# A change to a kernel

A Trainium2 kernel in raw Bass. Each change is traced through the code before it is run; then its result is given, and at the end why.

## The inputs

From the reference program:

~~~python
D_MODEL = 1024
BATCH = 1
SEQ = 128
DEPTH = 2
DEC_BATCH = 1
DEC_SEQ = 128
PAST_LEN = 128
GRID_W = 64
ROPE_BASE = 10000.0
NORM_EPS = 1e-6
QBLK = 128
GLA_HEADS = 4
GLA_DK = 32
GLA_DV = 64
GLA_GATE_RANK = 16
GLA_GATE_NORM = 16.0
GLA_CHUNK = 64
MLA_HEADS = 4
MLA_Q_RANK = 256
MLA_KV_RANK = 128
MLA_NOPE = 64
MLA_ROPE = 32
MLA_DV = 64
RET_HEADS = 4
RET_DK = 64
RET_DV = 64
RET_CHUNK = 64
GQA_HEADS = 4
GQA_KV_HEADS = 2
GQA_HD = 64
WINDOW = 128
WBLK = 128
MIX_W = GLA_HEADS * GLA_DV + MLA_HEADS * MLA_DV + RET_HEADS * RET_DV + GQA_HEADS * GQA_HD
IN_SPLITS = (
    GLA_HEADS * GLA_DK, GLA_HEADS * GLA_DK, GLA_HEADS * GLA_DV, GLA_HEADS * GLA_DV, GLA_GATE_RANK, GLA_GATE_RANK,
    MLA_Q_RANK, MLA_KV_RANK, MLA_ROPE,
    RET_HEADS * RET_DK, RET_HEADS * RET_DK, RET_HEADS * RET_DV, RET_HEADS * RET_DV,
    GQA_HEADS * GQA_HD, GQA_KV_HEADS * GQA_HD, GQA_KV_HEADS * GQA_HD,
)
IN_WIDTH = sum(IN_SPLITS)
D_FF = 2816
N_EXPERTS = 8
TOP_K = 2
~~~

The reference program's inputs, by name, type and shape:

~~~text
x_prompt: float32 [1, 128, 1024]
x_sample: float32 [1, 128, 1024]
state_gla: float32 [1, 2, 2, 4, 32, 64]
state_ret: float32 [1, 2, 2, 4, 64, 64]
cache_mla_ckv: float32 [1, 2, 128, 128]
cache_mla_krope: float32 [1, 2, 128, 32]
cache_gqa_k: float32 [1, 2, 2, 128, 64]
cache_gqa_v: float32 [1, 2, 2, 128, 64]
c: float32 [1, 1024]
c_ctx: float32 [1024]
norm1_g: float32 [2, 1024]
norm2_g: float32 [2, 1024]
final_norm_g: float32 [1024]
w_mod: float32 [2, 1024, 6144]
b_mod: float32 [2, 6144]
w_in: float32 [2, 1024, 2752]
w_out: float32 [2, 1024, 1024]
gla_gate_w: float32 [2, 2, 16, 128]
gla_gate_b: float32 [2, 2, 128]
mla_q_norm_g: float32 [2, 256]
mla_w_q_up: float32 [2, 256, 384]
mla_kv_norm_g: float32 [2, 128]
mla_w_kv_up: float32 [2, 128, 512]
ret_decay: float32 [2, 2, 4]
gqa_sink: float32 [2, 4]
ffn_w_gate: float32 [1, 1024, 2816]
ffn_w_up: float32 [1, 1024, 2816]
ffn_w_down: float32 [1, 2816, 1024]
moe_router: float32 [1, 1024, 8]
moe_w_gate: float32 [1, 8, 1024, 3584]
moe_w_up: float32 [1, 8, 1024, 3584]
moe_w_down: float32 [1, 8, 3584, 1024]
~~~

## The kernel

This version passes the check below. Parts that the changes do not touch are left out, as marked.

~~~python
import itertools
from contextlib import ExitStack
import numpy as np
import concourse.bass as bass
from concourse import mybir
F32 = mybir.dt.float32
U32 = mybir.dt.uint32
I32 = mybir.dt.int32
ALU = mybir.AluOpType
ACT = mybir.ActivationFunctionType
AX = mybir.AxisListType.X
P = 128
NS = 2
EPS = 1e-6
GRID_W, ROPE_BASE = 64, 10000.0
GLA_GATE_NORM = 16.0
LEVELS = 7
# ... lines 18 to 20 left out
_at = 0
for _name, _w in WIDTHS:
    COL[_name] = (_at, _at + _w)
# ... lines 24 to 30 stand in the diff
    CCOL[_name] = (_at, _at + _w)
    _at += _w
N_CONST = _at
N_FIXED = CCOL["masks"][0] + 2 * 2048
# ... lines 35 to 38 left out
TILES = 3
CAP = 32 * TILES
FEW = 64
def constant_table():
    t = np.arange(P)
    out = np.zeros((P, N_CONST), np.float32)
    def put(name, a):
        lo, hi = CCOL[name]
        out[:, lo:hi] = np.asarray(a, np.float32).reshape(P, hi - lo)
    put("ident", np.eye(P))
    masks = []
    u, i = t[:, None], t[None, :]
    for level in range(LEVELS):
        half = 64 >> level
        block = t // (2 * half)
        second = (t % (2 * half)) >= half
        masks.append((block[:, None] == block[None, :]) & (second[:, None] != second[None, :]))
    put("masks", np.stack(masks, 1))
    put("scan", np.stack([u > i, u < i, u <= i, u >= i], 1) / GLA_GATE_NORM)
    put("dist", np.stack([np.maximum(i - u, 0), np.maximum(u - i, 0)], 1))
    put("pos", np.stack([P - 1 - t, t, t + 1, P - t], 1))
    rows, cols = (t // GRID_W).astype(np.float32), (t % GRID_W).astype(np.float32)
    for d in (64, 32):
        quarter = d // 4
        inv = np.power(np.float32(ROPE_BASE), -np.arange(quarter, dtype=np.float32) / np.float32(quarter))
        ang = np.concatenate([rows[:, None] * inv, cols[:, None] * inv], axis=1).astype(np.float32)
# ... lines 65 to 70 stand in the diff
    L = io["w_in"].shape[0]
    KT = D // P
    D_FF = io["ffn_w_gate"].shape[-1]
    E, D_FFE = io["moe_w_gate"].shape[1], io["moe_w_gate"].shape[-1]
# ... lines 75 to 81 left out
    UNITS = D_FFE // 512
    MOE_PAGES = 6 * UNITS
    MOE_TILES = UNITS * TILES
    assert FEW == CAP - 32 and MOE_PAGES % MOE_SLOTS == 0 and MOE_TILES % 3 == 0
    pages = []
    def mod_pages(layer, third):
        return [("mod_bias", layer, third, 0)] + [("mod", layer, third, kt) for kt in range(KT)]
# ... lines 89 to 107 left out
    with ExitStack() as ctx:
        def sb(name, shape, dt=F32):
            return ctx.enter_context(nc.sbuf_tensor(name, shape, dt))
        def sem(name):
            return ctx.enter_context(nc.semaphore(name))
# ... lines 113 to 132 left out
        hT = sb("hT", [P, KT, NS * P])
        row = sb("row", [P, NS, D])
        mixed = sb("mixed", [P, 768])
# ... lines 136 to 142 left out
        ones32 = sb("ones32", [1, 32])
        pick = sb("pick", [P, NS, P])
        stat = sb("stat", [P, 160])
        half_neg = sb("half_neg", [P, 4])
# ... lines 147 to 159 left out
        ctx_ckv = sb("ctx_ckv", [P, P])
        ctx_kr = sb("ctx_kr", [P, 32])
        ctx_k = sb("ctx_k", [P, 2, 64])
# ... lines 163 to 172 stand in the diff
        route_i = sb("route_i", [P, NS, 8], U32)
        slot_f = sb("slot_f", [P, 4, 4])
        slot_w = sb("slot_w", [P, 4], I32)
        slot_r = sb("slot_r", [P, 4], I32)
        ps = ctx.enter_context(nc.psum_tensor("ps", [P, 8, 512], F32))
        def cut(buf, at, *shape):
            n = int(np.prod(shape))
# ... lines 180 to 185 left out
        def take(at, *shape):
            return cut(scratch, at, *shape)
# ... lines 188 to 196 left out
        o_ss = [stat[:, 64 + 8 * k:68 + 8 * k] for k in range(4)]
        o_rs = [stat[:, 68 + 8 * k:72 + 8 * k] for k in range(4)]
        r_qT = [take(3840, H, P), cut(area, 1664, H, P)]
        r_kT = [take(4352, H, P), cut(area, 2176, H, P)]
        r_att = [take(4864, H, P), cut(area, 2688, H, P)]
        r_kd = take(2048, 2, 256)
        rope_t = [row[:, 0, 256 * k:256 * k + 256] for k in range(4)]
        g_st = row[:, 1, 0:512].rearrange("p (d n) -> p d n", d=2)
        r_st = row[:, 1, 512:1024].rearrange("p (a n) -> p a n", a=2 * H)
        a_q = [take(0, H, 96), cut(area, 0, H, 96)]
        a_k = [take(384, 1, H, 96), cut(area, 384, 2, H, 96)]
        a_v = [take(768, 1, H, 64), cut(area, 1152, 2, H, 64)]
        a_qT = [take(1024, H, P), cut(area, 1664, H, P)]
        a_kT = [take(1536, 1, H, P), cut(area, 2176, 2, H, P)]
        a_p = [take(2048, H, P), cut(area, 3200, H, 256)]
        a_pT = [take(2560, 1, H, P), cut(area, 4224, 2, H, P)]
        m_q, m_ckv = [take(3072, 256), cut(area, 5248, 256)], [take(3328, P), cut(area, 5504, P)]
        m_qT = [take(3456, 3, P), cut(area, 5632, 4, P)]
        m_ss, m_vs, m_rs = stat[:, 96:100], stat[:, 100:104], stat[:, 104:108]
        def a_stat(s, k):
            return stat[:, 112 + 24 * s + 4 * k:116 + 24 * s + 4 * k]
# ... lines 218 to 224 stand in the diff
        e_hid = take(2048 + KT * CAP + 384, 2, TILES, P)
        e_hidT = take(2048 + KT * CAP + 384 + 768, 4, CAP)
        e_y = take(2048 + KT * CAP + 384 + 768 + 384, D)
        e_rows = o_scratch[0:CAP].rearrange("p a n -> p (a n)")
        slot_in, slot_out = (io[name].rearrange("(r d) -> r d", d=D) for name in ("slot_in", "slot_out"))
        NO_SLOT = E * CAP
        sel = mixed[:, 0:NS * P].rearrange("p (s n) -> p s n", s=NS)[:, :, 0:CAP]
        sel_w = mixed[:, 256:256 + NS * P].rearrange("p (s n) -> p s n", s=NS)
        sel_wT = mixed[:, 512:512 + NS * P].rearrange("p (s n) -> p s n", s=NS)
        s_sg, s_hid = e_h.rearrange("p k n -> p (k n)")[:, 0:256], e_hid.rearrange("p a b c -> p (a b c)")[:, 0:256]
        def c(name):
            lo, hi = CCOL[name]
            return const[:, lo:hi]
# ... lines 238 to 242 left out
        ident = c("ident")
        masks = c("masks").rearrange("p (l t) -> p l t", l=LEVELS)
        scan = c("scan").rearrange("p (l t) -> p l t", l=4)
        dist = c("dist").rearrange("p (l t) -> p l t", l=2)
        def last(v, n):
            return v.unsqueeze(2).to_broadcast([v.shape[0], v.shape[1], n])
        def mid(v, n):
            return v.unsqueeze(1).to_broadcast([v.shape[0], n, v.shape[1]])
# ... lines 251 to 253 left out
        const_in, x_in, params_in, final_g_in = sem("const_in"), sem("x_in"), sem("params_in"), sem("final_g_in")
        const_set = sem("const_set")
# ... lines 256 to 285 left out
            sem("a_p_turned"), sem("a_p0_kept"), sem("a_p1_kept"), sem("a_out"), sem("a_mixed"))
        mix_turned, mix_kept_act, x_mixed = sem("mix_turned"), sem("mix_kept_act"), sem("x_mixed")
        logits_done, route_top, route_exp, route_ready = (sem("logits_done"), sem("route_top"), sem("route_exp"),
# ... lines 289 to 296 stand in the diff
        hid_turned, hidT_ready, y_copied_act, y_copied_dve, scatter_done, y_added = (
            sem("hid_turned"), sem("hidT_ready"), sem("y_copied_act"), sem("y_copied_dve"), sem("scatter_done"),
            sem("y_added"))
# ... lines 300 to 338 left out
        def _(sp):
            def source(key):
                kind, layer, i, kt = key
# ... lines 342 to 364 left out
            def wait_used(key):
                kind, layer, i, kt = key
                if kind == "mod_bias":
                    sp.wait_ge(mod_bias_used, 3 * layer + i + 1)
                elif kind == "mod":
                    sp.wait_ge(mod_used, KT * (3 * layer + i) + kt + 1)
# ... lines 371 to 437 left out
            with spill_if_any(sp):
                with sp.Fori(0, E) as e:
                    count = sp.value_load(moe_count[0:1, bass.ds(e, 1)], min_val=0, max_val=NS * P)
                    with sp.If(count > CAP):
                        for u in range(SPILL_UNITS):
                            sp.wait_ge(spill_down, e * SPILL_BLOCKS + max(1, 1 + FF * (u - 1)))
                            for k, kind in enumerate(("gate", "up", "down")):
# ... lines 445 to 451 left out
            for s, name in enumerate(("y_prompt", "y_sample")):
                sp.wait_ge(final_ready, s + 1)
                sp.dma_start(io[name][0], row[:, s, :]).then_inc(finished, 16)
            sp.wait_ge(finished, 32)
        @block.gpsimd
        def _(pool):
            g = nc.gpsimd
            steps = [0]
            def link(ins):
                steps[0] += 1
                ins.then_inc(pool_step, 1)
                pool.wait_ge(pool_step, steps[0])
# ... lines 464 to 466 left out
            table = CCOL["scan"][0]
            pool.dma_start(x[:, 0, :], io["x_prompt"][0]).then_inc(x_in, 16)
# ... lines 469 to 475 stand in the diff
                with nc.allow_non_contiguous_dma(reason="vectors of one number per partition"):
                    for k, name in enumerate(("norm1_g", "norm2_g")):
                        pool.dma_start(gT[:, k, :], io[name][layer].rearrange("(k p) -> p k", p=P)).then_inc(gains_in, 16)
                pool.dma_start(decay[:], io["ret_decay"][layer:layer + 1].rearrange("l d h -> l (d h)").to_broadcast([P, 2 * H]))\
                    .then_inc(gains_in, 16)
            def rstd(m):
                for s in range(NS):
                    pool.wait_ge(var_ready, NS * m + s + 1)
                    g.tensor_tensor(stat[:, 4 + s:5 + s], stat[:, 2 + s:3 + s], half_neg[:, 0:1],
                                    ALU.pow).then_inc(rstd_ready, 1)
            def load_params(layer):
                def ld(dst, src):
                    pool.dma_start(dst, src).then_inc(params_in, 16)
                with nc.allow_non_contiguous_dma(reason="vectors of one number per partition"):
                    ld(q_g[:], io["mla_q_norm_g"][layer].rearrange("(k p) -> p k", p=P))
                ld(kv_g[:], io["mla_kv_norm_g"][layer:layer + 1, :].to_broadcast([P, P]))
# ... lines 492 to 496 left out
                ld(sink[:], io["gqa_sink"][layer:layer + 1, :].to_broadcast([P, H]))
# ... lines 498 to 505 left out
            def rope(v, n, d):
                x1, x2 = v[:, :, 0:d // 2], v[:, :, d // 2:d]
                cos, sin = mid(c(f"cos{d}"), n), mid(c(f"sin{d}"), n)
# ... lines 509 to 513 left out
                link(g.tensor_tensor(x1, ta, tb, ALU.subtract))
                return g.tensor_tensor(x2, tc, td, ALU.add)
            load_gains(0)
# ... lines 517 to 523 stand in the diff
                    pool.wait_ge(stored, 16 * stores_per_layer * layer)
                    load_gains(layer)
                    load_params(layer)
# ... lines 527 to 529 left out
                def o_power(k):
                    pool.wait_ge(o_var, k + 1)
                    g.tensor_tensor(o_rs[k % 4], o_ss[k % 4], half_neg[:], ALU.pow).then_inc(o_rstd, 1)
# ... lines 533 to 535 left out
                g.tensor_tensor(m_rs, m_vs, half_neg[:], ALU.pow).then_inc(m_rstd, 1)
# ... lines 537 to 561 left out
                if layer == 0:
                    for j in range(E):
                        pool.dma_start(io["slot_in"][j * CAP * D:(j + 1) * CAP * D].rearrange("(p n) -> p n", p=P), mixed[:])\
                            .then_inc(slots_zeroed, 16)
                    pool.dma_start(io["slot_out"][(E - 1) * CAP * D:E * CAP * D].rearrange("(p n) -> p n", p=P), mixed[:])\
                        .then_inc(slots_zeroed, 16)
                    pool.dma_start(slot_out[NO_SLOT:NO_SLOT + 1, 0:768], mixed[0:1, :]).then_inc(slots_zeroed, 16)
                    pool.dma_start(slot_out[NO_SLOT:NO_SLOT + 1, 768:D], mixed[0:1, 0:D - 768]).then_inc(slots_zeroed, 16)
                rstd(2 * layer + 1)
            pool.wait_ge(x_mixed, 2 * L - 1)
            pool.dma_start(final_g, io["final_norm_g"].rearrange("(a d) -> a d", a=1).to_broadcast([P, D]))\
# ... lines 573 to 580 stand in the diff
                                         row[:, s, :], None).then_inc(slots_in, 16)
            pool.wait_ge(slots_in, 64)
            for e in range(1, E):
                if e > 1:
                    pool.wait_ge(gather_done, e)
                pool.dma_start(e_rows, slot_in[e * CAP:(e + 1) * CAP, :]).then_inc(rows_in, 16)
                pool.wait_ge(y_copied_act, e + 1)
                pool.wait_ge(y_copied_dve, e + 1)
                pool.dma_start(slot_out[(e - 1) * CAP:e * CAP, :], e_y[0:CAP, :]).then_inc(y_stored, 16)
            pool.wait_ge(y_stored, 16 * (E - 1))
            pool.wait_ge(gather_done, 1)
            for s in range(NS):
                for k, to in enumerate((f_y, row)):
                    g.indirect_dma_start(to[:, s, :], None, slot_out,
                                         bass.IndirectOffsetOnAxis(ap=slot_r[:, 2 * s + k:2 * s + k + 1].bitcast(U32), axis=0))\
# ... lines 596 to 599 left out
        def _(pe):
            mm, turn = nc.tensor.matmul, nc.tensor.transpose
            def mod_steps(i, lo, hi):
                layer, third = i // 3, i % 3
                for step in range(lo, hi):
                    if step == 0:
                        if i:
                            pe.wait_ge(mod_kept, i)
                        key, left = ("mod_bias", layer, third, 0), ones32[:]
# ... lines 609 to 662 left out
            def gla_gates(layer):
                pe.wait_ge(params_in, 16 * (N_PARAMS * (layer + 1) + 1))
# ... lines 665 to 695 left out
            def gla_out(layer, s):
# ... lines 697 to 706 left out
                if s == 1:
                    for d in range(2):
                        ins = mm(ps[:, 3, 0:256], g_x[:, 7 + 8 * d, :], s0_gla[:, d, :], start=False, stop=(d == 1),
                                 skip_group_check=True)
# ... lines 711 to 829 left out
            def mixers_one(layer):
                m1 = 3 * layer + 1
# ... lines 832 to 906 left out
            def out_project(layer):
# ... lines 908 to 911 left out
                for i in range(KT // 2):
# ... lines 913 to 915 left out
                    for s in range(NS):
                        for half in range(2):
                            for k in range(2):
                                kt = 2 * i + k
# ... lines 920 to 930 left out
            def down(dp, k, hid, blk, n_blocks, done):
                dv = dp.rearrange("p (b n) -> p b n", b=2)
                for s in range(NS):
                    for half in range(2):
                        ins = mm(ps[:, 2 * s + half, :], hid[:, P * s:P * s + P],
# ... lines 936 to 955 left out
            def route():
                pe.wait_ge(params_in, 16 * (N_PARAMS * L + 1))
# ... lines 958 to 988 stand in the diff
                for kt in range(KT):
                    ins = turn(ps[:, 2 + kt // 4, P * (kt % 4):P * (kt % 4) + CAP], e_rows[:, P * kt:P * kt + P],
                               ident[0:CAP, 0:CAP])
                ins.then_inc(gather_done, 1)
            def scatter(s):
                for half in range(2):
                    ins = mm(ps[:, 2 + 2 * s + half, :], sel_wT[:, s, :], e_y[:, HALF * half:HALF * half + HALF],
                             start=True, stop=True)
                ins.then_inc(scatter_done, 1)
            def experts():
# ... lines 999 to 1001 left out
                def gate_up_pair(u, kt, g):
                    j, k = 6 * u + 2 * (kt // (KT // 2)), kt % (KT // 2)
                    a, b = moe_at[j % MOE_SLOTS], moe_at[(j + 1) % MOE_SLOTS]
                    off = 512 * k + P * g
                    first = arena[:, a + off:a + off + 1]
                    return bass.AP(tensor=first.tensor, offset=first.offset, ap=[list(first.ap[0]), [b - a, 2], [1, P]])
                def tile_gate_up(e, u, t, tiles):
                    i = TILES * u + t
                    pe.wait_ge(hid_ready, e * MOE_TILES + (DENSE_BLOCKS + i - 2))
                    for kt in range(KT):
                        for g in range(4):
                            ins = mm(ps[32 * g:32 * g + 32, 4 + i % 3, 0:256], e_h[:, kt, 32 * t:32 * t + 32],
                                     gate_up_pair(u, kt, g), start=(kt == 0), stop=(kt == KT - 1))
# ... lines 1015 to 1020 left out
                def unit_down(e, u, tiles):
# ... lines 1022 to 1024 left out
                    for g in range(4):
                        at = moe_at[(6 * u + 4 + g // 2) % MOE_SLOTS] + D * (g % 2)
                        first, final = u == 0 and g == 0, u == UNITS - 1 and g == 3
                        for t in range(tiles):
                            for q in range(4):
                                ins = mm(y_part(q, t), e_hidT[:, g, 32 * t:32 * t + 32],
                                         arena[:, at + QUARTER * q:at + QUARTER * q + QUARTER],
                                         start=(first and t % 2 == 0), stop=(final and t in (1, 2)),
                                         skip_group_check=True)
# ... lines 1034 to 1067 left out
            def spill():
                pe.wait_ge(y_added, 2)
                with spill_if_any(pe):
                    pe.sem_inc(spill_down, 1)
                    pe.sem_inc(spill_gu, 1)
                    with pe.Fori(0, E) as e:
                        count = pe.value_load(moe_count[0:1, bass.ds(e, 1)], min_val=0, max_val=NS * P)
                        with pe.If(count > CAP):
# ... lines 1076 to 1083 left out
                                pe.wait_ge(spill_hid, e * SPILL_BLOCKS + (blk + 2))
                                down(arena[:, at + 2 * PAGE:at + 3 * PAGE], k, s_hid, blk, SPILL_BLOCKS, spill_down)
                        with pe.Else():
# ... lines 1087 to 1093 stand in the diff
                    mod_steps(0, 0, KT + 1)
                    pe.wait_ge(const_in, 16)
                    mod_turn(0)
# ... lines 1097 to 1111 left out
        def _(act):
            a_ = nc.scalar
            steps = [0]
            def link(ins):
                steps[0] += 1
                ins.then_inc(act_step, 1)
                act.wait_ge(act_step, steps[0])
            def keep_hidden_turned(n, tiles):
                act.wait_ge(hid_turned, n)
                a_.copy(e_hidT[:, :, 0:32 * tiles].rearrange("p g (t n) -> p t g n", t=tiles),
# ... lines 1122 to 1140 left out
            def norm_squares(m, between=None):
                for s in range(NS):
# ... lines 1143 to 1148 left out
                    a_.activation(row[:, s, :], x[:, s, :], ACT.Square, accum_out=stat[:, s:s + 1]).then_inc(sq_ready, 1)
# ... lines 1150 to 1165 left out
            def gla_decays(layer, s):
                act.wait_ge(sums_done, NS * layer + s + 1)
                a_.copy(run_sums, ps[:, 3 + s, 0:3 * P]).then_inc(runs_kept, 1)
# ... lines 1169 to 1173 left out
            def mixers_one(layer):
# ... lines 1175 to 1192 left out
                a_.copy(g_st.rearrange("p l t -> p (l t)"), ps[:, 4, :]).then_inc(g_state_kept, 1)
# ... lines 1194 to 1201 left out
            def mixers_two(layer):
                n = NS * layer
                keep_mod_rows(3 * layer + 1)
                for s in range(NS):
                    act.wait_ge(r_turned, n + s + 1)
                    a_.copy(r_qT[s][0:64].rearrange("p l t -> p (l t)"), ps[0:64, 3 * s, :]).then_inc(r_q_kept, 1)
                keep_mod(3 * layer + 1)
                act.wait_ge(r_out_done, n + 1)
                a_.copy(r_st[0:64].rearrange("p l t -> p (l t)"), ps[0:64, 1, :]).then_inc(r_state_kept, 1)
                for s in range(NS):
                    o_square(4 * layer + 2 + s)
                    act.wait_ge(m_q_done, n + s + 1)
                    a_.copy(a_q[s].rearrange("p h d -> p (h d)"), ps[:, 3 * s, 0:384]).then_inc(m_q_kept, 1)
                for kind in range(2):
                    dk, scale = ((96, 96 ** -0.5), (64, 64 ** -0.5))[kind]
                    for s in range(NS):
                        act.wait_ge(a_turned, 4 * layer + 2 * kind + s + 1)
                        a_.copy(a_qT[s][0:dk].rearrange("p l t -> p (l t)"), ps[0:dk, 3 * s, :]).then_inc(a_q_kept, 1)
# ... lines 1220 to 1233 left out
                    for s in range(NS):
                        act.wait_ge(a_p_turned, 4 * layer + 2 * kind + s + 1)
                        a_.copy(a_pT[s][:, 0].rearrange("p l t -> p (l t)"), ps[:, 3 * s + 2, :]).then_inc(a_p0_kept, 1)
# ... lines 1237 to 1244 left out
            a_.activation(cond[:], cond_raw[:].rearrange("p s k -> p k s").unsqueeze(2).to_broadcast([P, KT, 16, NS]), ACT.Silu).then_inc(cond_ready, 1)
            for layer in range(L):
                norm_squares(2 * layer)
                if layer == 0:
                    act.wait_ge(const_set, 1)
# ... lines 1250 to 1271 left out
                if layer % 2 == 0:
                    for blk in range(DENSE_BLOCKS):
                        act.wait_ge(gu_done, blk + 1)
                        if blk >= 2:
# ... lines 1276 to 1285 stand in the diff
                    def expert(e, tiles):
                        for u in range(UNITS):
                            for t in range(tiles):
# ... lines 1289 to 1302 left out
                        for t in range(tiles):
                            for q in range(2):
                                ins = a_.copy(y_row_part(q, t), y_part(q, t))
# ... lines 1306 to 1327 left out
        def _(dve):
            v = nc.vector
            steps = [0]
            def link(ins):
                steps[0] += 1
                ins.then_inc(dve_step, 1)
                dve.wait_ge(dve_step, steps[0])
            def norm_rows(m):
# ... lines 1336 to 1339 left out
                for s in range(NS):
                    dve.wait_ge(rstd_ready, NS * m + s + 1)
                    v.tensor_scalar(row[:, s, :], x[:, s, :], stat[:, 4 + s:5 + s], None, ALU.mult).then_inc(xn_ready, 1)
# ... lines 1343 to 1354 left out
            def o_variance(k):
                dve.wait_ge(o_sq_ready, k + 1)
                link(v.tensor_reduce(o_ss[k % 4], heads(o_sq[k % 4], H), AX, ALU.add))
                v.tensor_scalar(o_ss[k % 4], o_ss[k % 4], 1.0 / 64, EPS, ALU.mult, ALU.add).then_inc(o_var, 1)
# ... lines 1359 to 1404 left out
            def mixers_one(layer):
# ... lines 1406 to 1421 left out
                v.tensor_scalar(variances[:, 1, :], sums[:, 1, :], 1.0 / 128, EPS, ALU.mult, ALU.add).then_inc(m_var, 1)
                gla_decayed(layer, 0)
                dve.wait_ge(params_in, 16 * (N_PARAMS * (layer + 1) + 1))
# ... lines 1425 to 1450 left out
            def ret_keep_out(layer, s):
# ... lines 1452 to 1455 left out
                else:
# ... lines 1457 to 1459 left out
                    v.tensor_tensor(out, out, tmp, ALU.add).then_inc(o_kept, 1)
# ... lines 1461 to 1503 left out
            def attention_keep(layer, s, kind):
                kt = (2, 6)[kind]
# ... lines 1506 to 1553 left out
            for layer in range(L):
# ... lines 1555 to 1581 left out
                link(v.tensor_tensor(ret_D[:], ret_D[:], mid(ident, H), ALU.add))
                mixers_one(layer)
                mixers_two(layer)
                def add_to_x(y, gate, k):
                    for s in range(NS):
                        link(v.tensor_tensor(row[:, s, :], y[:, D * s:D * s + D], gates[:, gate, s, :], ALU.mult))
                        v.tensor_tensor(x[:, s, :], x[:, s, :], row[:, s, :], ALU.add)\
# ... lines 1589 to 1592 left out
                v.scalar_tensor_tensor(scale_A[:, 1], mod_T[:, 3], 1.0, last(gT[:, 1, :], NS), ALU.add, ALU.mult)\
# ... lines 1594 to 1601 left out
                if layer % 2 == 0:
# ... lines 1603 to 1606 left out
                        v.tensor_tensor(f_hid[:, blk % 4, :], f_sg[:, blk % 2, :], ps[:, 4 + blk % 4, 256:512], ALU.mult)\
                            .then_inc(hid_ready, 1)
                    dve.wait_ge(down_done, DENSE_BLOCKS)
# ... lines 1610 to 1658 stand in the diff
                    def expert(e, tiles):
                        for u in range(UNITS):
                            for t in range(tiles):
                                i = TILES * u + t
                                dve.wait_ge(silu_ready, e * MOE_TILES + (DENSE_BLOCKS + i + 1))
# ... lines 1664 to 1669 stand in the diff
                                    ins = v.tensor_scalar(sel_w[:, s, :], iota[:, 0:P], moe_pos[:, s, e:e + 1],
                                                          moe_w[:, s, e:e + 1], ALU.is_equal, ALU.mult)
                                ins.then_inc(sel_w_ready, 1)
# ... lines 1673 to 1688 left out
                    def find_slots():
                        raw, flag, other, mask = (slot_f[:, k, :] for k in range(4))
                        for s in range(NS):
                            for k in range(2):
                                link(v.scalar_tensor_tensor(t_w[:, s, :], iota[:, 0:E], t_idx[:, s, k:k + 1], moe_pos[:, s, 0:E],
                                                            ALU.is_equal, ALU.mult))
                                link(v.tensor_reduce(raw[:, 2 * s + k:2 * s + k + 1], t_w[:, s, :], AX, ALU.add))
                        link(v.tensor_scalar(flag, raw, float(CAP), None, ALU.is_ge))
                        link(v.scalar_tensor_tensor(raw.rearrange("p (s k) -> p s k", s=NS), t_idx[:, :, 0:2], float(CAP),
                                                    raw.rearrange("p (s k) -> p s k", s=NS), ALU.mult, ALU.add))
                        link(v.tensor_scalar(other, iota[:, 0:4], float(P), c("pos")[:, 1:2], ALU.mult, ALU.add))
                        link(v.scalar_tensor_tensor(other, other, float(NO_SLOT), raw, ALU.add, ALU.subtract))
                        link(v.tensor_tensor(other, other, flag, ALU.mult))
                        v.tensor_tensor(slot_w[:], raw, other, ALU.add).then_inc(slots_ready, 1)
                        link(v.tensor_scalar(mask.rearrange("p (s k) -> p s k", s=NS), t_idx[:, :, 0:2], float(E - 1), None,
                                             ALU.is_equal))
                        link(v.tensor_tensor(mask, mask, flag, ALU.max))
                        link(v.tensor_scalar(other, raw, -1.0, float(NO_SLOT), ALU.mult, ALU.add))
                        link(v.tensor_tensor(other, other, mask, ALU.mult))
                        link(v.tensor_tensor(slot_r[:], raw, other, ALU.add))
                    def join_slots(s, k):
                        dve.wait_ge(y_back, 64)
                        if k == 0:
                            v.tensor_scalar(f_y[:, s, :], f_y[:, s, :], stat[:, 52 + s:53 + s], None, ALU.mult).then_inc(y_joined, 1)
                        else:
                            dve.wait_ge(y_joined, 2 * s + 1)
# ... lines 1715 to 1721 stand in the diff
                    v.memset(stat[:, 60:61], 0.0).then_inc(y_kept, 1)
                    dve.sem_inc(y_copied_dve, 1)
                    for e in range(E):
                        expert(e, TILES)
                    for s in range(NS):
                        dve.wait_ge(scatter_done, s + 1)
                        dve.wait_ge(y_joined, 4)
                        v.tensor_tensor(f_y[:, s, :], ps[:, 2 + 2 * s:4 + 2 * s, :].rearrange("p b n -> p (b n)"), f_y[:, s, :],
                                        ALU.add).then_inc(y_added, 1)
                    dve.wait_ge(y_added, 2)
                    with spill_if_any(dve):
                        dve.sem_inc(spill_hid, 1)
                        dve.sem_inc(spill_y, 1)
                        with dve.Fori(0, E) as e:
                            count = dve.value_load(moe_count[0:1, bass.ds(e, 1)], min_val=0, max_val=NS * P)
                            with dve.If(count > CAP):
# ... lines 1738 to 1743 left out
                                for s in range(NS):
                                    v.scalar_tensor_tensor(f_y[:, s, :], ps[:, 2 * s:2 * s + 2, :].rearrange("p b n -> p (b n)"),
                                                           moe_spill[:, s, bass.ds(e, 1)], f_y[:, s, :], ALU.mult, ALU.add)\
# ... lines 1747 to 1756 left out
            for s in range(NS):
                dve.wait_ge(sq_ready, 2 * NS * L + s + 1)
                v.tensor_scalar(stat[:, 2 + s:3 + s], stat[:, s:s + 1], 1.0 / D, EPS, ALU.mult, ALU.add).then_inc(var_ready, 1)
# ... lines 1760 to 1769 left out
    arrays, io = {}, {}
# ... lines 1771 to 1773 left out
        io[name] = nc.dram_tensor(f"in_{name}", a.shape, mybir.dt.from_np(a.dtype), kind="ExternalInput").ap()
# ... lines 1775 to 1784 left out
        io[name] = nc.dram_tensor(f"out_{name}", shapes[name], F32, kind="ExternalOutput").ap()
# ... lines 1786 to 1791 left out
~~~

## The check

Each version is built for the chip and then run in the instruction-level simulator with its race detector on. The run must end, and the outputs must be finite and agree with the reference within bounds. A version can fail by a data race, a semaphore race, a deadlock, NaN or inf, wrong values, a read of memory that it has not written, or a refusal by the build. The simulator fills memory that was never written with NaN and refuses most reads of bytes that still belong to an earlier tile. The race detector takes semaphore waits and drains, with what follows from them, as order. Queue order serves between TensorE's matmuls and transposes, except in the row-tile case below; on another engine it does not order a compute instruction's write after an earlier compute instruction's read, whatever the distance. It also counts as data races, when nothing orders them, two engines on one PSUM bank and 32-partition quadrant, reads included; two matmuls from different row tiles of one tiling mode into one bank and quadrant; and two Pool instructions in which different Q7 cores both read or both write the same 16 partitions, the cores being counted from each operand's start partition. A wait on an engine's compute instruction covers its earlier compute instructions. Most reads of SBUF or PSUM bytes last written under another tensor's name are refused, padding included.

## Change 1, to the kernel above

~~~diff
--- before.py
+++ after.py
@@ -24,7 +24,7 @@
     _at += _w
 IN_WIDTH = _at
 CONSTS = [("ident", P), ("scan", 4 * P), ("dist", 2 * P), ("pos", 4), ("cos64", 32), ("sin64", 32), ("cos32", 16),
-          ("sin32", 16), ("iota", P), ("masks", LEVELS * P)]
+          ("sin32", 16), ("iota", P), ("fold", 8), ("ones", P), ("masks", LEVELS * P)]
 CCOL = {}
 _at = 0
 for _name, _w in CONSTS:
@@ -65,6 +65,8 @@
         put(f"cos{d}", np.cos(ang))
         put(f"sin{d}", np.sin(ang))
     put("iota", np.tile(t, (P, 1)))
+    put("fold", (t[:, None] % 32) == np.arange(8)[None, :])
+    put("ones", np.full((P, P), 1.0 / GLA_GATE_NORM))
     return out
 def hybrid_step(nc, io):
     D = io["x_prompt"].shape[-1]
@@ -163,10 +165,11 @@
         ctx_v = sb("ctx_v", [P, 2, 64])
         s0_gla = sb("s0_gla", [P, 2, 256])
         s0_ret = sb("s0_ret", [64, 2, H, 64])
-        router = sb("router", [P, KT, E])
+        router = sb("router", [P, KT, 32])
         moe_w = sb("moe_w", [P, NS, E + 1])
         moe_m = sb("moe_m", [P, NS, E + 1])
         moe_pos = sb("moe_pos", [P, NS, E + 1])
+        moe_off = sb("moe_off", [P, NS, E + 1])
         moe_spill = sb("moe_spill", [P, NS, E])
         moe_count = sb("moe_count", [1, E], I32)
         moe_most = sb("moe_most", [1, 1], I32)
@@ -218,7 +221,8 @@
         A_SHIFT, A_SUM, A_SINK, A_SINK_EXP, A_MAX, A_INV = range(6)
         f_sg, f_hid = take(0, 2, 256), take(512, 4, 256)
         t_logit, t_top, t_idx = take(5376, NS, 8), take(5392, NS, 8), take(5408, NS, 8)
-        t_w, t_count = take(5424, NS, 8), take(5440, 8)
+        t_w, t_count, t_first = take(5424, NS, 8), take(5440, 8), take(5448, NS, 8)
+        t_part = take(0, NS, P)
         f_y = take(0, NS, D)
         e_h = take(2048, KT, CAP)
         e_sg = take(2048 + KT * CAP, 3, P)
@@ -289,8 +293,8 @@
                                                           sem("route_ready"))
         gu_done, silu_ready, hid_ready, down_done, y_kept = (sem("gu_done"), sem("silu_ready"), sem("hid_ready"),
                                                              sem("down_done"), sem("y_kept"))
-        h_back, h_rows_act, h_rows_dve, places_done = (sem("h_back"), sem("h_rows_act"), sem("h_rows_dve"),
-                                                       sem("places_done"))
+        h_back, h_rows, places_done = sem("h_back"), sem("h_rows"), sem("places_done")
+        logits_kept, logits_folded, pos_kept = sem("logits_kept"), sem("logits_folded"), sem("pos_kept")
         sel_ready, sel_w_ready, sel_w_turned, sel_wT_ready, gather_done, gathered_act, gathered_dve = (
             sem("sel_ready"), sem("sel_w_ready"), sem("sel_w_turned"), sem("sel_wT_ready"), sem("gather_done"),
             sem("gathered_act"), sem("gathered_dve"))
@@ -469,7 +473,8 @@
             pool.dma_start(x[:, 1, :], io["x_sample"][0]).then_inc(x_in, 16)
             pool.dma_start(const[:, 0:table], io["constants"][:, 0:table]).then_inc(const_in, 16)
             for k, (dst, value) in enumerate([(mod_row[:], 0.0), (s0_gla[:], 0.0), (w_lr[:], 0.0), (lrT[32:33, :, :], 1.0),
-                                              (half_neg[:], -0.5), (ones32[:], 1.0), (mixed[:], 0.0)]):
+                                              (half_neg[:], -0.5), (ones32[:], 1.0), (mixed[:], 0.0),
+                                              (router[:], 0.0)]):
                 g.memset(dst, value).then_inc(const_set, 1)
                 pool.wait_ge(const_set, k + 1)
             def load_gains(layer):
@@ -517,7 +522,7 @@
             pool.dma_start(const[:, table:], io["constants"][:, table:]).then_inc(tables_in, 16)
             rstd(0)
             load_params(0)
-            pool.dma_start(router[:], io["moe_router"][0].rearrange("(k p) e -> p k e", p=P)).then_inc(params_in, 16)
+            pool.dma_start(router[:, :, 0:E], io["moe_router"][0].rearrange("(k p) e -> p k e", p=P)).then_inc(params_in, 16)
             for layer in range(L):
                 if layer:
                     pool.wait_ge(x_mixed, 2 * layer - 1)
@@ -573,8 +578,7 @@
                 .then_inc(final_g_in, 16)
             pool.wait_ge(slots_zeroed, 16 * (E + 3))
             pool.wait_ge(slots_ready, 1)
-            pool.wait_ge(h_rows_act, 1)
-            pool.wait_ge(h_rows_dve, 1)
+            pool.wait_ge(h_rows, NS)
             for s in range(NS):
                 for k in range(2):
                     g.indirect_dma_start(slot_in, bass.IndirectOffsetOnAxis(ap=slot_w[:, 2 * s + k:2 * s + k + 1].bitcast(U32), axis=0),
@@ -958,31 +962,42 @@
                 pe.wait_ge(h_ready, 2 * L)
                 pe.wait_ge(h_ready_act, 2 * L)
                 for s in range(NS):
+                    logit_parts(s)
+                rows_back(0)
+                for s in range(NS):
+                    fold_logits(s)
+                rows_back(1)
+                places()
+                gather()
+            def logit_parts(s):
+                for kt in range(KT):
+                    g = kt % 4
+                    ins = mm(ps[32 * g:32 * g + 32, 5, P * s:P * s + P], router[:, kt, :], hT[:, kt, P * s:P * s + P],
+                             start=(kt < 4), stop=(kt >= 4))
+                ins.then_inc(logits_done, 1)
+            def fold_logits(s):
+                pe.wait_ge(logits_kept, s + 1)
+                mm(ps[:, 7, E * s:E * s + E], t_part[:, s, :], c("fold"), start=True, stop=True).then_inc(logits_folded, 1)
+            def rows_back(s):
+                for kt in range(KT):
+                    ins = turn(ps[:, 2 * s + kt // 4, P * (kt % 4):P * (kt % 4) + P], hT[:, kt, P * s:P * s + P], ident)
+                ins.then_inc(h_back, 1)
+            def places():
+                pe.wait_ge(route_ready, 1)
+                m0, m1 = moe_m[:, 0, 0:E], moe_m[:, 1, 0:E]
+                earlier, every = scan[:, 1, :], c("ones")
+                mm(ps[:, 4, 0:E], earlier, m0, start=True, stop=True)
+                mm(ps[:, 4, E:2 * E], earlier, m1, start=True, stop=False)
+                mm(ps[:, 4, E:2 * E], every, m0, start=False, stop=True)
+                mm(ps[:, 4, 2 * E:3 * E], every, m0, start=True, stop=False)
+                mm(ps[:, 4, 2 * E:3 * E], every, m1, start=False, stop=True).then_inc(places_done, 1)
+            def gather():
+                pe.wait_ge(sel_ready, 1)
+                for s in range(NS):
+                    pe.wait_ge(h_rows, s + 1)
                     for kt in range(KT):
-                        ins = mm(ps[:, 4, E * s:E * s + E], hT[:, kt, P * s:P * s + P], router[:, kt, :],
-                                 start=(kt == 0), stop=(kt == KT - 1))
-                ins.then_inc(logits_done, 1)
-                for s in range(NS):
-                    for kt in range(KT):
-                        ins = turn(ps[:, 2 * s + kt // 4, P * (kt % 4):P * (kt % 4) + P], hT[:, kt, P * s:P * s + P], ident)
-                ins.then_inc(h_back, 1)
-                pe.wait_ge(route_ready, 1)
-                after, before = scan[:, 0, :], scan[:, 1, :]
-                m0, m1 = moe_m[:, 0, 0:E], moe_m[:, 1, 0:E]
-                for o, terms in ((0, [(before, m0)]), (E, [(before, m1), (after, m0), (before, m0)]),
-                                 (2 * E, [(after, m0), (before, m0), (after, m1), (before, m1)])):
-                    for k, (tri, m) in enumerate(terms):
-                        ins = mm(ps[:, 5, o:o + E], tri, m, start=(k == 0), stop=(k == len(terms) - 1))
-                ins.then_inc(places_done, 1)
-                pe.wait_ge(h_rows_act, 1)
-                pe.wait_ge(h_rows_dve, 1)
-                pe.wait_ge(sel_ready, 1)
-                gather()
-            def gather():
-                for kt in range(KT):
-                    for s in range(NS):
                         ins = mm(ps[:, 2 + kt // 4, P * (kt % 4):P * (kt % 4) + CAP], row[:, s, P * kt:P * kt + P],
-                                 sel[:, s, :], start=(s == 0), stop=(s == NS - 1))
+                                 sel[:, s, :], start=(s == 0), stop=(s == NS - 1), skip_group_check=True)
                 ins.then_inc(gather_done, 1)
             def gather_turn(e):
                 pe.wait_ge(rows_in, 16 * e)
@@ -1087,7 +1102,7 @@
                             pe.wait_ge(spill_down, e * SPILL_BLOCKS + 1)
                             pe.sem_inc(spill_gu, SPILL_BLOCKS)
                             pe.sem_inc(spill_down, SPILL_BLOCKS)
-            pe.wait_ge(const_set, 7)
+            pe.wait_ge(const_set, 8)
             pe.wait_ge(cond_ready, 1)
             for layer in range(L):
                 if layer == 0:
@@ -1276,10 +1291,11 @@
                             act.wait_ge(hid_ready, blk - 1)
                         a_.activation(f_sg[:, blk % 2, :], ps[:, 4 + blk % 4, 0:256], ACT.Silu).then_inc(silu_ready, 1)
                 else:
+                    for s in range(NS):
+                        act.wait_ge(h_back, s + 1)
+                        a_.copy(row[:, s, :], ps[:, 2 * s:2 * s + 2, :].rearrange("p b n -> p (b n)")).then_inc(h_rows, 1)
                     act.wait_ge(route_top, 1)
                     a_.activation(stat[:, 50:52], stat[:, 48:50], ACT.Exp).then_inc(route_exp, 1)
-                    act.wait_ge(h_back, 1)
-                    a_.copy(row[:, 0, :], ps[:, 0:2, :].rearrange("p b n -> p (b n)")).then_inc(h_rows_act, 1)
                     def keep_gathered():
                         a_.copy(e_h[:, 0:4, :], ps[:, 2, :].rearrange("p (k n) -> p k n", k=4)[:, :, 0:CAP])\
                             .then_inc(gathered_act, 1)
@@ -1610,49 +1626,49 @@
                     dve.wait_ge(gate_kept, 2 * layer + 2)
                     add_to_x(ps[:, 0:4, :].rearrange("p b n -> p (b n)"), 1, 2 * layer + 2)
                 else:
-                    dve.wait_ge(logits_done, 1)
-                    link(v.tensor_copy(t_logit.rearrange("p s e -> p (s e)"), ps[:, 4, 0:NS * E]))
+                    iota = c("iota")
+                    v.memset(moe_m[:], 0.0)
+                    link(v.memset(moe_pos[:], 0.0))
                     for s in range(NS):
+                        dve.wait_ge(logits_done, s + 1)
+                        v.tensor_copy(t_part[:, s, :], ps[:, 5, P * s:P * s + P]).then_inc(logits_kept, 1)
+                    for s in range(NS):
+                        dve.wait_ge(logits_folded, s + 1)
+                        link(v.tensor_copy(t_logit[:, s, :], ps[:, 7, E * s:E * s + E]))
                         link(v.max(t_top[:, s, :], t_logit[:, s, :]))
                         link(v.max_index(route_i[:, s, :], t_top[:, s, :], t_logit[:, s, :]))
                     link(v.tensor_copy(t_idx, route_i[:]))
+                    eights = mid(iota[:, 0:E], NS)
+                    v.tensor_tensor(t_first, eights, t_idx[:, :, 0:1].to_broadcast([P, NS, E]), ALU.is_equal)
+                    link(v.tensor_tensor(t_w, eights, t_idx[:, :, 1:2].to_broadcast([P, NS, E]), ALU.is_equal))
+                    v.tensor_tensor(moe_m[:, :, 0:E], t_first, t_w, ALU.add).then_inc(route_ready, 1)
+                    dve.wait_ge(route_ready, 1)
                     v.tensor_tensor(stat[:, 48:50], t_top[:, :, 1], t_top[:, :, 0], ALU.subtract).then_inc(route_top, 1)
-                    dve.wait_ge(route_exp, 1)
-                    link(v.tensor_scalar(stat[:, 52:54], stat[:, 50:52], 1.0, None, ALU.add))
-                    link(v.reciprocal(stat[:, 52:54], stat[:, 52:54]))
-                    link(v.tensor_tensor(stat[:, 54:56], stat[:, 50:52], stat[:, 52:54], ALU.mult))
-                    link(v.memset(moe_m[:], 0.0))
-                    link(v.memset(moe_w[:], 0.0))
-                    iota = c("iota")
-                    for s in range(NS):
-                        first, second = t_idx[:, s, 0:1], t_idx[:, s, 1:2]
-                        link(v.tensor_scalar(moe_m[:, s, 0:E], iota[:, 0:E], first, None, ALU.is_equal))
-                        link(v.tensor_scalar(t_w[:, s, :], iota[:, 0:E], second, None, ALU.is_equal))
-                        link(v.tensor_scalar(moe_w[:, s, 0:E], moe_m[:, s, 0:E], stat[:, 52 + s:53 + s], None, ALU.mult))
-                        link(v.scalar_tensor_tensor(moe_w[:, s, 0:E], t_w[:, s, :], stat[:, 54 + s:55 + s], moe_w[:, s, 0:E],
-                                                    ALU.mult, ALU.add))
-                    v.tensor_tensor(moe_m[:, :, 0:E], moe_m[:, :, 0:E], t_w, ALU.add).then_inc(route_ready, 1)
-                    dve.wait_ge(h_back, 1)
-                    v.tensor_copy(row[:, 1, :], ps[:, 2:4, :].rearrange("p b n -> p (b n)")).then_inc(h_rows_dve, 1)
+                    link(v.tensor_scalar(moe_off[:], moe_m[:], -1.0, None, ALU.add))
                     dve.wait_ge(places_done, 1)
-                    link(v.memset(moe_pos[:], 0.0))
-                    link(v.tensor_scalar(moe_pos[:, :, 0:E], ps[:, 5, 0:NS * E].rearrange("p (s e) -> p s e", s=NS),
-                                         GLA_GATE_NORM, None, ALU.mult))
-                    link(v.tensor_tensor(moe_pos[:, 1, 0:E], moe_pos[:, 1, 0:E], moe_m[:, 0, 0:E], ALU.add))
-                    link(v.scalar_tensor_tensor(moe_spill[:], moe_pos[:, :, 0:E], float(CAP), moe_w[:, :, 0:E], ALU.is_ge, ALU.mult))
-                    link(v.scalar_tensor_tensor(moe_pos[:], moe_pos[:], 1.0, moe_m[:], ALU.add, ALU.mult))
-                    link(v.tensor_scalar(moe_pos[:], moe_pos[:], -1.0, None, ALU.add))
-                    link(v.scalar_tensor_tensor(t_count, ps[:, 5, 2 * E:3 * E], GLA_GATE_NORM, moe_m[:, 0, 0:E],
-                                                ALU.mult, ALU.add))
-                    link(v.tensor_tensor(moe_count[:], t_count[0:1, :], moe_m[0:1, 1, 0:E], ALU.add))
-                    link(v.tensor_tensor(t_count[0:1, :], t_count[0:1, :], moe_m[0:1, 1, 0:E], ALU.add))
-                    link(v.tensor_reduce(stat[0:1, 61:62], t_count[0:1, :], AX, ALU.max))
-                    link(v.tensor_tensor(moe_most[:], stat[0:1, 61:62], moe_m[0:1, 0, E:E + 1], ALU.add))
-                    def select(e):
+                    link(v.scalar_tensor_tensor(moe_pos[:, :, 0:E], ps[:, 4, 0:NS * E].rearrange("p (s e) -> p s e", s=NS),
+                                                GLA_GATE_NORM, moe_m[:, :, 0:E], ALU.mult, ALU.mult))
+                    link(v.tensor_tensor(moe_pos[:], moe_pos[:], moe_off[:], ALU.add))
+                    def weights():
+                        dve.wait_ge(route_exp, 1)
+                        link(v.tensor_scalar(stat[:, 52:54], stat[:, 50:52], 1.0, None, ALU.add))
+                        link(v.reciprocal(stat[:, 52:54], stat[:, 52:54]))
+                        link(v.tensor_tensor(stat[:, 54:56], stat[:, 50:52], stat[:, 52:54], ALU.mult))
+                        link(v.memset(moe_w[:], 0.0))
                         for s in range(NS):
-                            ins = v.tensor_scalar(sel[:, s, :], iota[:, 0:CAP], moe_pos[:, s, bass.ds(e, 1)], None,
-                                                  ALU.is_equal)
-                        ins.then_inc(sel_ready, 1)
+                            link(v.tensor_scalar(moe_w[:, s, 0:E], t_first[:, s, :], stat[:, 52 + s:53 + s], None, ALU.mult))
+                            link(v.scalar_tensor_tensor(moe_w[:, s, 0:E], t_w[:, s, :], stat[:, 54 + s:55 + s], moe_w[:, s, 0:E],
+                                                        ALU.mult, ALU.add))
+                        link(v.scalar_tensor_tensor(moe_spill[:], moe_pos[:, :, 0:E], float(CAP), moe_w[:, :, 0:E],
+                                                    ALU.is_ge, ALU.mult))
+                    def counts():
+                        link(v.tensor_scalar(t_count, ps[:, 4, 2 * E:3 * E], GLA_GATE_NORM, None, ALU.mult))
+                        link(v.tensor_tensor(moe_count[:], t_count[0:1, :], moe_m[0:1, 0, E:E + 1].to_broadcast([1, E]), ALU.add))
+                        link(v.tensor_reduce(stat[0:1, 61:62], t_count[0:1, :], AX, ALU.max))
+                        link(v.tensor_tensor(moe_most[:], stat[0:1, 61:62], moe_m[0:1, 0, E:E + 1], ALU.add))
+                    def select():
+                        v.tensor_tensor(sel, mid(iota[:, 0:CAP], NS), moe_pos[:, :, 0:1].to_broadcast([P, NS, CAP]), ALU.is_equal)\
+                            .then_inc(sel_ready, 1)
                     def keep_gathered():
                         v.tensor_copy(e_h[:, 4:8, :], ps[:, 3, :].rearrange("p (k n) -> p k n", k=4)[:, :, 0:CAP])\
                             .then_inc(gathered_dve, 1)
@@ -1664,6 +1680,7 @@
                                 v.tensor_tensor(e_hid[:, u % 2, t, :], e_sg[:, i % 3, :], ps[:, 4 + i % 3, P:2 * P], ALU.mult)\
                                     .then_inc(hid_ready, steps_of(t, tiles))
                             if e == 0 and u == 0:
+                                weights()
                                 find_slots()
                             if e == E - 1 and u == 1:
                                 for s in range(NS):
@@ -1715,7 +1732,8 @@
                             v.scalar_tensor_tensor(f_y[:, s, :], row[:, s, :], stat[:, 54 + s:55 + s], f_y[:, s, :],
                                                    ALU.mult, ALU.add).then_inc(y_joined, 1)
                     dve.wait_ge(slots_zeroed, 16 * (E + 3))
-                    select(0)
+                    select()
+                    counts()
                     dve.wait_ge(gather_done, 1)
                     keep_gathered()
                     link(v.memset(e_y, 0.0))
~~~

### Trace

1. The hunks, in order.
 - CONSTS gains `fold` (8 columns) and `ones` (128), placed before `masks`; `constant_table` fills both.
 - `router` widens from [P, KT, 8] to [P, KT, 32]; `moe_off` [P, 2, 9] is new.
 - Scratch views: `t_first` at 5448 (16 columns) and `t_part` at 0 (256 columns).
 - Semaphores: `h_rows` replaces `h_rows_act` and `h_rows_dve`; `logits_kept`, `logits_folded` and `pos_kept` are new.
 - Pool: an eighth memset, of `router`; the router DMA goes to `router[:, :, 0:E]`; the scatter waits on `h_rows` at NS.
 - PE: `route` is split into logit_parts (bank 5), fold_logits (bank 7), rows_back (banks 0-3), places (bank 4) and gather (banks 2 and 3, now with s as the outer loop).
 - PE waits for `const_set` at 8.
 - ACT copies both halves of `row` out of PSUM.
 - DVE: routing is rewritten; `weights()` moves into expert 0, and `counts()` comes after `select()`.

2. Constants. `fold` at [t, e] is 1 where t % 32 == e, and `ones` is 1/16. `table` is the start of `scan`, so both new columns come in with the second constants DMA, `const[:, table:]`. `N_FIXED` and N_CONST are computed from CCOL and follow. Growth per partition is 544 bytes of constants, 768 of router and 72 of moe_off; the whole total cannot be formed from the printed lines. Nothing is found here.

3. Router padding. Who writes columns 8 to 31? `(router[:], 0.0)` does, with `pool.wait_ge(const_set, k + 1)` after it, so the memset is complete before the DMA into 0:E is issued. `pe.wait_ge(const_set, 8)` covers PE, and params_in covers the DMA. Closed by those two waits.

4. logit_parts(s), by hand. For kt = 0..3, g = kt, with start=True into quadrant g of bank 5. For kt = 4..7, g = kt - 4, accumulating with stop=True. The Trainium skill says that a starting matmul clears the written bits of the bank in the quadrants it writes. The four chains sit in four different quadrants, so none clears another's bits. At s = 1 the starts clear the bits of columns 0:128, but that group is already complete and its data stays. Partition 32g + e holds the partial logit of expert e from kt = g and g + 4, and `fold` sums over g. The arithmetic is right. All matmuls use full-height rows, so no pair is from different row tiles.

5. Who touches bank 5 at the same time? PE issues `for s in range(NS): logit_parts(s)` with no wait between the trips. Trip 0 ends with `ins.then_inc(logits_done, 1)`, giving 1, and trip 1 starts its eight matmuls into `ps[32 * g:32 * g + 32, 5, 128:256]`. DVE runs `dve.wait_ge(logits_done, s + 1)`, which at s = 0 needs only 1, then `v.tensor_copy(t_part[:, 0, :], ps[:, 5, 0:128])`. That reads all four quadrants of bank 5.
 Does anything order that read against trip 1's writes? PE's first wait on DVE's `logits_kept` is in fold_logits, after both trips. DVE does not wait for logits_done at 2 until s = 1. So the read at s = 0 and the matmuls of s = 1 are unordered on one bank and quadrant. Disjoint columns do not help: the skill's PSUM page says that disjoint columns of one bank and quadrant still collide. This is a data race under the stated check.

6. Bank 7, same question. `fold_logits(0)` waits for logits_kept at 1 and `fold_logits(1)` for 2. DVE makes both copies before it waits for `logits_folded` at 1, so logits_kept can already be 2. DVE then reads `ps[:, 7, 0:8]` while PE may write `ps[:, 7, 8:16]`. PE waits for nothing that follows that read. A second unordered pair.

7. rows_back and ACT. rows_back(0) writes banks 0 and 1 and raises h_back to 1; ACT reads banks 0 and 1. rows_back(1) writes banks 2 and 3, which differ. For s = 1, ACT waits for h_back at 2. That part closes on different banks.

8. gather against ACT. At s = 0 gather waits for `sel_ready` at 1 and `h_rows` at 1, then writes banks 2 and 3. ACT's second copy, which gives h_rows 2, reads those same banks. Does sel_ready imply that copy? DVE reaches `select()` through logits_folded, route_ready, places_done and slots_zeroed; the `route_exp` wait has moved into `weights()`, which runs later. PE itself waits for h_rows at 2 only in trip s = 1. So the printed waits do not order the ACT read of banks 2 and 3 before gather's first writes: a third race, which could destroy row 1's data as well.

9. gather's accumulation. Now s is outer. At s = 0, kt = 0, 1, 2, 3 each start in bank 2, at columns 0, 128, 256 and 384. Each start clears the written bits of the whole bank, so after kt = 3 only columns 384:480 have theirs set. At s = 1, kt = 0 with start=False finds clear bits and overwrites, as do kt = 1 and 2; only kt = 3 adds. Bank 3 behaves alike for kt = 4..7. The prompt rows' share of e_h is lost for six of eight kt. `skip_group_check=True` does not alter the bits. This would give wrong values for expert 0.

10. Positions. places uses bank 4 after route_ready; each chain is finished before the next start in the bank. `earlier` counts u < i over 16, and GLA_GATE_NORM restores the count. moe_pos becomes count·m + (m - 1): the count where chosen, -1 elsewhere. Column E is 0 + (-1). moe_off is linked before use, and `moe_m` is waited for through route_ready. Closed.

11. Remaining reads. `counts()` reads bank 4 after select, before DVE's gathered_dve increment; whether the first bank 4 matmul of expert 0 waits for that rests on left-out lines. `t_first` at 5448 to 5464 lies above e_y, which is 4352 to 5376 with KT·CAP = 768, so `weights()` finds it intact. t_part shares columns with f_y, which is written later. The vector operands keep at most one PSUM tensor each, and the broadcast views are ordinary steps of 0. No refusal is visible.

12. Weighing. The build has no printed reason to refuse, and no wait cycle is seen: logits_kept, logits_folded, h_back and h_rows each have their increments. The first fault met is the bank 5 pair of step 5, unordered on every schedule; steps 6 and 8 add two more. The overwritten sums of step 9 are also certain, but come later and show only in the compared outputs. The forecast is a data race on a PSUM bank.

Verdict before the run: it fails with a data race (chance of passing: 2 in 100).

### Result

The version failed with a data race.

~~~text
PsumBankConflict: PSUM bank conflict (core 0): DVE READ(ps) and the earlier PE WRITE(ps) both use PSUM bank 5, partitions 0-31, and nothing orders them: the earlier instruction is PE instruction #1725 and engine DVE is only synchronized with PE instructions through #1720.
Prior Instruction I-3576 :  PE Matmult out=[dt.float32@ps_set+2688:[[4096, 32], [1, 128]]] in=[dt.float32@hT_set+1152:[[2048, 128], [1, 128]], dt.float32@router_set+128:[[256, 128], [1, 32]]] start_tensor_calc=False stop_tensor_calc=True tile_size=(128, 32) tile_position=(0, 0) 
Current Instruction I-15411 : DVE TensorCopy wait:S[logits_done]>=1 out=[dt.float32@scratch_set:[[5504, 128], [1, 128]]] in=[dt.float32@ps_set+2560:[[4096, 128], [1, 128]]]  update:S[logits_kept]++1
~~~

## Trying a fix

Step 5 found it: PE's #1725 is a trip-1 logit matmul into bank 5, and the DVE copy waits only for `logits_done` at 1. The repair tried here supplies that order, and mends steps 6, 8 and 9 in the fold, rows_back and gather lines.

~~~diff
--- before.py
+++ after.py
@@ -981,5 +981,5 @@
             def rows_back(s):
                 for kt in range(KT):
-                    ins = turn(ps[:, 2 * s + kt // 4, P * (kt % 4):P * (kt % 4) + P], hT[:, kt, P * s:P * s + P], ident)
+                    ins = turn(ps[:, 2 - 2 * s + kt // 4, P * (kt % 4):P * (kt % 4) + P], hT[:, kt, P * s:P * s + P], ident)
                 ins.then_inc(h_back, 1)
             def places():
@@ -998,5 +998,6 @@
                     for kt in range(KT):
                         ins = mm(ps[:, 2 + kt // 4, P * (kt % 4):P * (kt % 4) + CAP], row[:, s, P * kt:P * kt + P],
-                                 sel[:, s, :], start=(s == 0), stop=(s == NS - 1), skip_group_check=True)
+                                 sel[:, s, :], start=(s == 0 and kt % 4 == 0),
+                                 stop=(s == NS - 1 and kt % 4 == 3), skip_group_check=True)
                 ins.then_inc(gather_done, 1)
             def gather_turn(e):
@@ -1294,5 +1295,5 @@
                     for s in range(NS):
                         act.wait_ge(h_back, s + 1)
-                        a_.copy(row[:, s, :], ps[:, 2 * s:2 * s + 2, :].rearrange("p b n -> p (b n)")).then_inc(h_rows, 1)
+                        a_.copy(row[:, s, :], ps[:, 2 - 2 * s:4 - 2 * s, :].rearrange("p b n -> p (b n)")).then_inc(h_rows, 1)
                     act.wait_ge(route_top, 1)
                     a_.activation(stat[:, 50:52], stat[:, 48:50], ACT.Exp).then_inc(route_exp, 1)
@@ -1631,8 +1632,8 @@
                     link(v.memset(moe_pos[:], 0.0))
                     for s in range(NS):
-                        dve.wait_ge(logits_done, s + 1)
+                        dve.wait_ge(logits_done, NS)
                         v.tensor_copy(t_part[:, s, :], ps[:, 5, P * s:P * s + P]).then_inc(logits_kept, 1)
                     for s in range(NS):
-                        dve.wait_ge(logits_folded, s + 1)
+                        dve.wait_ge(logits_folded, NS)
                         link(v.tensor_copy(t_logit[:, s, :], ps[:, 7, E * s:E * s + E]))
                         link(v.max(t_top[:, s, :], t_logit[:, s, :]))
~~~

DVE reads banks 5 and 7 only after both trips; PE needs no DVE result between them, so no cycle arises. The prompt rows now leave through banks 2 and 3, so `h_rows` at 1 frees these for gather while ACT reads banks 0 and 1. One start per bank lets trip 1 add everywhere. Space is unchanged. The remaining risk is a fault in left-out lines, such as the wait before expert 0 reuses bank 4. Chance of passing: 83 in 100.

The patched version passed the check.

The run confirms the patch as a whole; no hunk was tested alone, and it was not run on a chip. It cures the fault but gives up DVE's copy at s = 0 during trip 1. The forecast's "PE needs no DVE result between them" is false for bank 7: `fold_logits(1)` waits for `logits_kept` at 2, which DVE gives before its `logits_folded` wait. The bank 4 risk was a guess at left-out lines.

## Why change 1 failed

The deciding rule, in the Trainium skill's PSUM page, is that two engines may not touch one bank and quadrant at once, even in disjoint columns. The kernel before the change was protected there: its `logits_done` came once, after both samples. On a chip the same overlap raises `PSUM_COLLISION` and can corrupt the read, by that page; not run.

The trace in hindsight. Step 5 decided it: the pair it names, DVE's copy at s = 0 against trip 1's matmuls in bank 5, is the message's pair. The failing run settles only step 5. The faults of steps 6, 8 and 9 did not show in it; the code bears them out, and the patched version has none: `dve.wait_ge(logits_folded, NS)` puts both folds before the first read of bank 7, `2 - 2 * s` puts the rows that the first `h_rows` covers in banks 2 and 3, and `start=(s == 0 and kt % 4 == 0)` clears each bank once. Step 11 left the `counts()` read against expert 0's matmuls open, on left-out lines; the patched version keeps those counts in bank 4, and its run met no race there.

To carry over. When a completion signal is split per sample so that a reader can start earlier, check that the producer's next trip does not write the PSUM bank and quadrants still being read; disjoint columns do not separate them.
